# A change to a kernel

A Trainium2 kernel in raw Bass. Each change is traced through the code before it is run; then its result is given, and at the end why.

## The inputs

From the reference program:

~~~python
D_MODEL = 1024
BATCH = 1
SEQ = 256
DEPTH = 1
CHUNK = 64
N_ATTN_HEADS = 8
HEAD_DIM = 64
ATTN_WIDTH = N_ATTN_HEADS * HEAD_DIM
CONV_GROUPS = 8
CONV_WIDTH_CH = 512
CONV_K = 3
Q_BLOCK = 128
FFN_HIDDEN = int(math.ceil(8 * D_MODEL / 3 / 256) * 256)
RMS_EPS = 1e-6
_COLS = [ATTN_WIDTH, ATTN_WIDTH, ATTN_WIDTH, N_ATTN_HEADS,
         CONV_WIDTH_CH, CONV_WIDTH_CH, CONV_WIDTH_CH,
         D_MODEL, D_MODEL]
IN_COLS = sum(_COLS)
_SPLITS = list(np.cumsum(_COLS)[:-1])
MEM_LEN = 256
RET_HEADS = 4
RET_HEAD_DIM = 128
RET_WIDTH = RET_HEADS * RET_HEAD_DIM
DIFF_HEADS = 4
DIFF_HALF_DIM = 64
DIFF_V_DIM = 2 * DIFF_HALF_DIM
DIFF_WIDTH = DIFF_HEADS * DIFF_V_DIM
MIX_WIDTH = RET_WIDTH + DIFF_WIDTH
IN_COLS_2 = 4 * RET_WIDTH + 3 * DIFF_WIDTH
MEM_HEADS = 4
MEM_HEAD_DIM = D_MODEL // MEM_HEADS
D_FF = 2816
CHUNK_2 = 128
EPS = 1e-6
NEG_BIG = -1e30
_drawn_inputs = setup_inputs
def setup_inputs(seed=0):
    out = dict(first_inputs(seed))
    for name, value in second_inputs(seed + 1).items():
        if name != "x":
            out[name + "_2"] = value
    return out
def setup_inputs(seed=0):
    import zlib
    import numpy as np
    out = dict(_drawn_inputs(seed))
    spreads = {}
    factors = {'norm_ffn1_2': 8.0,
     'norm_mix_2': 4.164,
     'ret_norm_2': 8.0,
     'diff_q_norm_2': 8.0,
     'diff_k_norm_2': 8.0,
     'diff_norm_2': 64.0,
     'norm_mem_q_2': 8.0,
     'norm_mem_kv_2': 8.0,
     'mem_q_norm_2': 8.0,
     'mem_k_norm_2': 8.0,
     'norm_ffn2_2': 26.08,
     'norm_out_2': 8.384}
    for name, (base, spread) in spreads.items():
        noise = np.random.default_rng([zlib.crc32(name.encode()), seed]).standard_normal(out[name].shape)
        drawn = base * np.exp(spread * noise) if base else spread * noise
        out[name] = __import__('jax').numpy.asarray(drawn.astype(out[name].dtype))
    for name, factor in factors.items():
        out[name] = (out[name] * factor).astype(out[name].dtype)
    return out
~~~

## The kernel

This version passes the check below. Parts that the changes do not touch are left out, as marked.

~~~python
from contextlib import ExitStack
import concourse.bass as bass
from concourse import mybir
F32 = mybir.dt.float32
F32R = mybir.dt.float32r
ALU = mybir.AluOpType
ACT = mybir.ActivationFunctionType
AX = mybir.AxisListType.X
P = 128
T = 256
D = 1024
KD = D // P
HID = 2816
PAIRS = HID // (2 * P)
CH = 2048
# ... lines 16 to 22 left out
DQ, DK, DV, RQ, RK, RV, RG = 102, 104, 106, 108, 110, 112, 114
# ... lines 24 to 27 left out
BY_ACT = {V, V + 1, *range(GATE_C, BR0), *range(MEMK, MEMK + 4), MEMV[0], MEMV[0] + 1, MEMV[1], MEMV[1] + 1, DQ, DQ + 1, DK, DK + 1, RV, RV + 1, RG, RG + 1,
          DV, DV + 1, *range(MEMQ, MEMQ + 4)}
TOKEN_PAIRS = [V, *range(GATE_C, BR0, 2), MEMK, MEMK + 2, MEMV[0], MEMV[1], DQ, DK, DV, RV, RG, MEMQ, MEMQ + 2]
# ... lines 31 to 41 left out
through_banks(range(DQ, RG + 2))
# ... lines 43 to 45 left out
S_FFN0, S_FFN1, S_MIX2, S_MEMQ, S_FFN2, S_OUT = range(6)
LAST = [OUT1 + 4, FFN[0] + FFN_CHUNKS, FFN[1] + FFN_CHUNKS, OUT2 + 4, OUTM + 4, FFN[2] + FFN_CHUNKS]
BY_TOKENS = [0, 2, 1, 3]
# ... lines 49 to 57 stand in the diff
C_ID, C_ONE, C_HALVES, C_TRI, C_CAUSAL, C_END = 0, 128, 256, 384, 640, 896
def build(nc, a, out):
    with ExitStack() as ctx:
        def sb(name, shape, dt=F32):
            return ctx.enter_context(nc.sbuf_tensor(name, shape, dt))
        def sem(name):
            return ctx.enter_context(nc.semaphore(name))
# ... lines 65 to 84 left out
        q_pad = sb("q_pad", [P, 2, 4, T])
# ... lines 86 to 89 left out
        gate = sb("gate", [P, 16, T])
# ... lines 91 to 93 left out
        par = sb("par", [P, P])
        first_rows = sb("first_rows", [KD, P])
        first_gain = sb("first_gain", [P, KD])
# ... lines 97 to 105 left out
        m_n = gate[:, 8:16, :].rearrange("p a b -> p (a b)").rearrange("p (t d) -> p t d", t=2)
        mem_nat = L1[:, :, :].rearrange("p a b -> p (a b)").rearrange("p (t d) -> p t d", t=2)
        mem_T = q_pad[:, :, :, :].rearrange("p a b t -> p (a b) t")
# ... lines 109 to 119 left out
        gate_c, gate_a = (gate[:, 8 * i:8 * i + 8, :].rearrange("p a b -> p (a b)").rearrange("p (t d) -> p t d", t=2)
                          for i in range(2))
        g_s, silu, u_s, h_T = (gate[:, 2 * i:2 * i + 2, :] for i in range(4))
        sel = table[:, 0:4, :].rearrange("p a b -> p (a b)").rearrange("p (h m) -> p h m", h=8)
# ... lines 124 to 134 stand in the diff
        a_T0 = gate[:, 0:4, :]
        a_T1 = gate[:, 4:6, :].rearrange("p a b -> p (a b)").rearrange("p (h q) -> p h q", h=4)
        rg_s = [L1[:, 2 * t:2 * t + 2, :].rearrange("p a b -> p (a b)") for t in range(2)]
        ret_n = L1[:, 4:8, :].rearrange("p a b -> p (a b)").rearrange("p (t n) -> p t n", t=2)
        diff_n = L0[:, :, :].rearrange("p a b -> p (a b)").rearrange("p (t n) -> p t n", t=2)
        unused = [gate[:, 8:12, :], gate[:, 12:16, :]]
        p_mem = L1
        raw_q = gate[:, 8:16, :].rearrange("p a b -> p (a b)").rearrange("p (t n) -> p t n", t=2)
        p_memT = L0[:, :, :].rearrange("p a b -> p (a b)").rearrange("p (h k q) -> p h k q", h=2, k=2)
        ident = const[:, C_ID:C_ID + P]
# ... lines 145 to 164 left out
        bank = [x[:, i, :] for x in (up_banks, gate_banks) for i in range(2)]
        bank += [ctx.enter_context(nc.psum_tensor(f"bank{i}", [P, 512], F32))[:, :] for i in range(4, 8)]
        pair = [b.rearrange("p (a t) -> p a t", a=2) for b in bank]
        quad = [b.rearrange("p (a t) -> p a t", a=4) for b in bank]
        UP, SUM, AUX, ACC = 0, 2, 3, 4
        gate_halves, up_halves = (x[:, :, :].rearrange("p m (s t) -> p m t s", s=2) for x in (gate_banks, up_banks))
        SCORES, TURN, VALUES = (ACC, ACC + 1, UP, UP + 1), (ACC + 2, SUM, SUM, UP), (ACC + 3, AUX, AUX, UP + 1)
        TURN_Q = (SUM, AUX, ACC, ACC + 1)
        MEM_TURN = (SUM, AUX, UP, UP + 1)
# ... lines 174 to 179 stand in the diff
        gain_landed, gain_turned, gain_done = sem("gain_landed"), sem("gain_turned"), sem("gain_done")
        wf_landed, mem_landed, table_landed = sem("wf_landed"), sem("mem_landed"), sem("table_landed")
        landed = [sem(f"landed{i}") for i in range(RING)]
# ... lines 183 to 193 left out
        x_turned, x_done = sem("x_turned"), sem("x_done")
        act_hi_done, act_lo_done = sem("act_hi_done"), sem("act_lo_done")
        aux_done, aux_free = sem("aux_done"), sem("aux_free")
# ... lines 197 to 227 left out
        w_in, w_in2 = a["w_in"][0], a["w_in_2"][0]
        def wait_read(engine, c):
            key = (c, 1) if c in BLOCKS else c
            engine.wait_ge(up_free_act if key in BY_ACT else up_free, FREED[key])
# ... lines 232 to 274 left out
        def _(sp):
            def slot(c):
                return c % RING
            def free(c):
                if isinstance(c, int) and c < RING:
                    return
                sp.wait_ge(lo_done, c - RING + 1)
            def whole(c, w, col, place):
                free(c)
                sp.dma_start(stage[:, place, :].rearrange("p (k n) -> p k n", k=KD),
                             w.rearrange("(k p) n -> p k n", p=P)[:, :, bass.ds(col, 2 * P)]
                             ).then_inc(landed[place], 16)
# ... lines 287 to 291 left out
            def wholes(c, w, col, n):
                for i in range(n):
                    whole(c + i, w, col + 256 * i, slot(c + i))
            def norm_rows(name):
                sp.dma_start(gain_rows[:, :], a[name][0:1, :].to_broadcast([P, D])).then_inc(rows_landed, 16)
# ... lines 297 to 299 left out
            def feed_forward(base, w_g, g_col, w_u, u_col, w_d, between=None):
                whole(base, w_g, g_col, slot(base))
                whole(base + 1, w_u, u_col, slot(base + 1))
                with sp.Fori(0, PAIRS - 2) as t:
                    c = base + 2 + t * 3
                    whole(c, w_g, t * 256 + (g_col + 256), slot(base + 2))
                    rows(c + 1, w_d, t * 256, 2, 0, D, slot(base + 3))
                    whole(c + 2, w_u, t * 256 + (u_col + 256), slot(base + 4))
                last = base + FFN_CHUNKS - 1
                whole(last - 3, w_g, (PAIRS - 1) * 256 + g_col, slot(last - 3))
                if between is not None:
                    between(0)
                whole(last - 2, w_u, (PAIRS - 1) * 256 + u_col, slot(last - 2))
                if between is not None:
                    between(1)
                for i in range(2):
                    rows(last - 1 + i, w_d, (PAIRS - 2 + i) * 256, 2, 0, D, slot(last - 1 + i))
                    if between is not None:
                        between(2 + i)
            sp.dma_start(x_n[:, :, :], a["x"][0].rearrange("(t p) d -> p t d", p=P)).then_inc(x_landed, 16)
# ... lines 320 to 324 left out
            sp.dma_start(const[:, P:C_END], a["consts"][:, P:C_END]).then_inc(const_landed, 16)
            wholes(K, w_in, 256 * 2, 1)
            sp.dma_start(wf[:, :, :], w_in.rearrange("(k p) n -> p k n", p=P)[:, :, 1536:1544]).then_inc(wf_landed, 16)
# ... lines 328 to 342 left out
            for i in range(4):
                rows(BR0 + i, a["w_branch"][0, i % 2], 0, 4, 512 * (i // 2), 512, slot(BR0 + i))
                if i == 1:
                    sp.wait_ge(y_done, 4)
                    sp.wait_ge(z_done, 2)
# ... lines 348 to 350 left out
            sp.wait_ge(pv_done, 4)
            norm_rows("norm_mix_post")
            for j in range(4):
                rows(OUT1 + j, a["w_out"][0], 256 * j, 2, 0, D, slot(OUT1 + j))
# ... lines 355 to 358 left out
            sp.wait_ge(m_gained, 4)
            norm_rows("norm_ffn_post")
            def key_blocks(j):
                if j == 0:
                    sp.wait_ge(kscaled_done, 4)
                for tb in (2 * j, 2 * j + 1):
                    for g in range(4):
                        r = slice(32 * g, 32 * g + 32)
                        sp.dma_start(mem_T[r, :, 32 * tb:32 * tb + 32],
                                     raw_k[32 * (tb % 4):32 * (tb % 4) + 32, tb // 4, :].rearrange("i (k f) -> i k f", k=KD)[:, :, r]
                                     ).then_inc(keys_landed, 16)
            feed_forward(FFN[0], a["w_gate_up"][0], 0, a["w_gate_up"][0], HID, a["w_down"][0], key_blocks)
# ... lines 371 to 381 stand in the diff
                token_pair(MEMQ + 2 * p, a["mem_w_q_2"][0], 512 * p)
            for j in range(4):
                rows(OUTM + j, a["mem_w_o_2"][0], 256 * j, 2, 0, D, slot(OUTM + j))
            sp.wait_ge(m_gained, 8)
            sp.wait_ge(pv_done, 6)
            norm_rows("norm_out_2")
            feed_forward(FFN[2], a["ffn2_w1_2"][0], 0, a["ffn2_w3_2"][0], 0, a["ffn2_w2_2"][0])
            for j in range(2):
                sp.wait_ge(nat_done[0], j + 1)
                store(sp, 0, j)
            sp.wait_ge(last_done, 1)
            store_part(sp, 2)
            sp.wait_ge(last_done, 2)
            store_part(sp, 3)
            sp.wait_ge(stored, 80)
        @block.tensor
        def _(pe):
# ... lines 399 to 529 left out
            def turn_x(n, h):
                for p in (2 * h, 2 * h + 1):
                    for t in range(2):
                        pe.wait_ge(x_done, 4 * n + 2 * h + max(t, p % 2) + 1)
                        for m in range(2):
                            d0 = (2 * p + m) * P
                            mm = pe.transpose(pair[ACC + p][:, m, t * P:t * P + P], x_n[:, t, d0:d0 + P], ident)
                    mm.then_inc(x_turned, 1)
            def aux(n):
                if n:
                    pe.wait_ge(aux_free, n)
            def logits(g, first, bias):
                qt, b = g // 4, g % 4
                nk = P * (qt + 1)
                if qt:
                    pe.wait_ge(lg_free, first + g - 2)
# ... lines 546 to 552 stand in the diff
                            own = slice(64 * i, 64 * i + 64)
                            mm = pe.matmul(pair[ACC + b + i][:, j - b, 0:nk], sel_r[own, 2 * j + i, :],
                                           negc[own, 0:nk], start=False, stop=True)
# ... lines 556 to 561 left out
            def down_product(wh, wl, hid_hi, hid_lo, first, done=None, cleared=None, cleared_before=0, between=None, order=range(4)):
                for q in order:
                    if cleared is not None:
                        pe.wait_ge(cleared, cleared_before + q + 1)
                    if between is not None and q == 3:
                        between()
                    ts, ns = slice(q % 2 * P, q % 2 * P + P), slice(512 * (q // 2), 512 * (q // 2) + 512)
                    if order is BY_TOKENS and q == 3:
                        for at in (0, 256):
                            for k in range(2):
                                cols = slice(512 + at, 512 + at + 256)
                                to = gate_banks[:, 0, 0:256] if at else bank[ACC + q][:, 0:256]
# ... lines 574 to 579 left out
                    for k in range(2):
                        mm = three(bank[ACC + q], hid_hi[:, k, ts], hid_lo[:, k, ts], wh[:, k, ns], wl[:, k, ns],
                                   first and k == 0, done is not None and k == 1, group=False)
                    if done is not None and q < 3:
# ... lines 584 to 593 left out
            def halves_product(banks, place, ready=None, base=0, between=None, second=None):
# ... lines 595 to 599 left out
                                     start=k == 0, stop=False, skip_group_check=True)
                def low(m, k):
                    return pe.matmul(banks[:, m, T:2 * T], wl[:, k, m * P:m * P + P], act_both[:, k, 0, :],
# ... lines 603 to 611 stand in the diff
                else:
                    for k in range(KD):
                        if between is not None and k == 2:
# ... lines 615 to 621 left out
            def feed_forward(f, prep, norm, banks_before, between=None):
                base, n = FFN[f], f * PAIRS
                pe.wait_ge(lo_done, base + 1)
                aux(A_BEFORE_FFN[f])
                halves_product(gate_banks, base % RING, act_lo_done, 8 * prep, between)
                def rows():
                    factor_rows(ROWS.index(norm), ACC)
                if f < 2:
                    rows()
                pe.wait_ge(lo_done, base + 2)
                for c in banks_before:
                    wait_read(pe, c)
                halves_product(up_banks, (base + 1) % RING, second=rows if f == 2 else None)
                s = [(base + 2 + j) % RING for j in range(3)]
                def body(t, first):
                    c = base + 2 + t * 3
                    pe.wait_ge(lo_done, c + 1)
                    pe.wait_ge(gate_read, t + (n + 1))
                    halves_product(gate_banks, s[0])
                    if first:
                        pe.wait_ge(rs_done, ROWS.index(norm) + 1)
                    ffn_chunk(c + 1, f, t, first, s[1])
                    pe.wait_ge(lo_done, c + 3)
                    pe.wait_ge(up_read, t + (n + 1))
                    halves_product(up_banks, s[2])
                body(0, "first")
                with pe.Fori(1, PAIRS - 2) as t:
                    body(t, "")
                last = base + FFN_CHUNKS - 1
                pe.wait_ge(lo_done, last - 2)
                pe.wait_ge(gate_read, n + PAIRS - 1)
                halves_product(gate_banks, (last - 3) % RING)
                pe.wait_ge(lo_done, last - 1)
                pe.wait_ge(up_read, n + PAIRS - 1)
                halves_product(up_banks, (last - 2) % RING)
                ffn_chunk(last - 1, f, PAIRS - 2, "", (last - 1) % RING)
                ffn_chunk(last, f, PAIRS - 1, "last", last % RING)
                pe.wait_ge(gate_read, n + PAIRS)
# ... lines 660 to 664 left out
            pe.transpose(bank[SUM][:, 0:KD], first_rows[:, :], ident[0:KD, 0:KD]).then_inc(gain_turned, 1)
# ... lines 666 to 684 left out
            pe.transpose(bank[SUM][:, 0:P], par_rows[:, :], ident).then_inc(par_turned, 1)
# ... lines 686 to 690 left out
            mm.then_inc(aux_done, 1)
# ... lines 692 to 700 left out
            mm.then_inc(aux_done, 1)
# ... lines 702 to 707 left out
            pe.matmul(bank[AUX][:, T + P:2 * T], logf_tok[:, 1, :], tri[:, 0:P],
                      start=False, stop=True).then_inc(aux_done, 1)
            up(GC + 1, act_hi, act_lo)
            up(HC, act_hi, act_lo)
            pe.wait_ge(aux_free, A_CUM + 1)
# ... lines 713 to 737 left out
            for b in range(4):
                own = [slice(64 * i, 64 * i + 64) for i in range(2)]
# ... lines 740 to 766 left out
            def turn_merged(h):
                for p in range(2):
                    for t in range(2):
                        pe.wait_ge(merged, 2 * h + t + 1)
                        for m in range(2):
                            d0 = (4 * h + 2 * p + m) * P
                            mm = pe.transpose(pair[UP + p][:, m, t * P:t * P + P], gate_c[:, t, d0:d0 + P], ident)
# ... lines 774 to 780 left out
            for j in range(4):
                pe.wait_ge(act_lo_done, 8 + 2 * j + 2)
                s = slice(2 * j, 2 * j + 2)
# ... lines 784 to 793 left out
            feed_forward(0, 2, N_FFN0, (MEMK + 2, MEMK + 3))
# ... lines 795 to 798 left out
            feed_forward(1, 3, N_FFN1, (MEMV[0], MEMV[0] + 1))
            up_tok(MEMV[1], mix_hi, mix_lo, 0)
# ... lines 801 to 819 stand in the diff
                for h in range(4):
                    mm = pe.transpose(quad[AUX][:, h, :], k_n[t][:, h * P:h * P + P], ident)
                mm.then_inc(aux_done, 1)
            up_tok(DV, act_hi, act_lo, 0)
            turn_diff_keys(0)
# ... lines 825 to 830 stand in the diff
            pe.wait_ge(aux_free, A_DK[1] + 1)
            for g in (4, 6):
                logits(g, 8, False)
            up(RQ + 1, act_hi, act_lo)
# ... lines 835 to 843 left out
            for t in range(2):
                for h in range(4):
                    hs = slice(h * P, h * P + P)
                    mm = pe.matmul(quad[DIFF_OUT[t]][:, h, :], p_T0[:, h, t * P:t * P + P], v_tok[:, 0, hs],
                                   start=True, stop=t == 0)
                    if t:
                        mm = pe.matmul(quad[DIFF_OUT[t]][:, h, :], p_T1[:, h, :], v_tok[:, 1, hs], start=False, stop=True)
# ... lines 851 to 853 left out
            for h in range(4):
                pe.matmul(pair[ACC + h // 2][:, h % 2, :], rk_T[:, h, 0:P], rq_T[:, h, :], start=True, stop=True)
            for h in range(4):
                mm = pe.matmul(quad[ACC + 2][:, h, :], rk_T[:, h, P:T], rq_T[:, h, P:T], start=True, stop=True)
            mm.then_inc(sc_done, 1)
            for t in range(2):
# ... lines 860 to 862 left out
                else:
                    pe.wait_ge(aux_free, A_DK[1] + 1)
# ... lines 865 to 899 left out
            def turn_query(h):
                for t in range(2):
                    wait_read(pe, MEMQ + h - h % 2 + t)
                    for i in range(2):
                        n0 = (2 * h + i) * P
                        mm = pe.transpose(pair[TURN_Q[h]][:, i, t * P:t * P + P], raw_q[:, t, n0:n0 + P], ident)
                mm.then_inc(q_turned, 1)
# ... lines 907 to 918 left out
            def mem_turn(h):
                pe.wait_ge(p_done, 4 + h + 1)
                for k in range(2):
                    for t in range(2):
                        mm = pe.transpose(pair[TURN[h]][:, k, t * P:t * P + P],
                                          p_mem[:, 2 * h + t, k * P:k * P + P], ident)
                mm.then_inc(tp_done, 1)
            def mem_values(h):
# ... lines 927 to 929 left out
                for e in range(2):
                    for k in range(2):
                        d0 = (2 * h + e) * P
                        mm = pe.matmul(pair[VALUES[h]][:, e, :], v_mem[:, k, d0:d0 + P], p_memT[:, h % 2, k, :],
                                       start=k == 0, stop=k == 1)
                mm.then_inc(pv_done, 1)
            def mem_output(h):
                pe.wait_ge(mixlo_done, 8 + 2 * h + 2)
                s = slice(2 * h, 2 * h + 2)
# ... lines 939 to 943 left out
            mem_scores(0)
            mem_scores(1)
# ... lines 946 to 953 stand in the diff
            mem_scores(3)
            mem_output(0)
# ... lines 956 to 962 left out
            feed_forward(2, 6, N_FFN2, (MEMQ + 2, MEMQ + 3), between=lambda: turn_x(S_FFN2, 1))
        @block.scalar
        def _(act):
            copy, table_exp = ACT.Copy, ACT.Exp
            def hi(c):
# ... lines 968 to 971 left out
                act.activation(w_hi[:, place, :], stage[:, place, :], copy).then_inc(hi_done, 1)
            def hi_in_loop(t, first):
# ... lines 974 to 976 left out
                act.activation(w_hi[:, place, :], stage[:, place, :], copy).then_inc(hi_done, 1)
            def gained(gains, col, turned, after, blocks=range(KD)):
                for b in blocks:
                    act.wait_ge(x_turned, 4 * turned + b // 2 + 1)
                    if b == 0 and after:
                        act.wait_ge(used, after)
                    act.activation(act_hi[:, b, :], pair[ACC + b // 2][:, b % 2, :], copy,
                                   scale=gains[:, col + b:col + b + 1]).then_inc(act_hi_done, 1)
# ... lines 985 to 998 left out
            def deviation(n):
                act.wait_ge(ms_done, n + 1)
                act.activation(deviations[n], mean_sq[n], ACT.Sqrt, bias=eps, scale=1.0 / D).then_inc(std_done, 1)
            def rows_out(n, of):
                act.wait_ge(rows_done, ROWS.index(n) + 1)
                act.activation(rs[:, :], bank[of][:, 0:T], copy).then_inc(rs_done, 1)
# ... lines 1005 to 1007 left out
            def scaled_tok(c, t, to, r):
                act.activation(to, token_result(act, c, t), copy, scale=r[:, t:t + 1]).then_inc(up_free_act, 1)
# ... lines 1010 to 1018 left out
            def feed_forward(f):
                base = FFN[f]
                def hidden(t, i):
                    act.wait_ge(gate_scaled, t + (f * PAIRS + i + 1))
                    act.activation(silu, g_s, ACT.Silu).then_inc(silu_done, 1)
                def hidden_hi(t, i, after, to):
                    act.wait_ge(h_done, t + (f * PAIRS + i + 1))
                    if after is not None:
                        act.wait_ge(used, after)
                    act.activation(to, h_T, copy).then_inc(ffn_hi_done, 1)
                hidden(0, 0)
                hidden_hi(0, 0, None if f == 0 else FFN[f - 1] + FFN_CHUNKS, ffn_hi[:, :, :])
                with act.Fori(0, PAIRS - 2) as t:
                    hi_in_loop(t, base + 4)
                    hidden(t, 1)
                    hi_in_loop(t, base + 5)
                    hi_in_loop(t, base + 6)
                    hidden_hi(t, 1, t * 3 + (base + 4), ffn_hi[:, :, :])
                last = base + FFN_CHUNKS - 1
                hi(last - 1)
                hi(last)
                hidden(PAIRS - 2, 1)
                hidden_hi(PAIRS - 2, 1, None, last_hi[:, :, :])
                if last + 1 < CHUNKS:
                    hi(last + 1)
                    hi(last + 2)
            act.dma_start(ident, a["consts"][:, C_ID:C_ID + P]).then_inc(ident_landed, 16)
# ... lines 1046 to 1049 left out
            second = slice(CH // 2, CH)
# ... lines 1051 to 1053 left out
            act.activation(w_hi[:, 0, second], stage[:, 0, second], copy).then_inc(hi_done, 1)
# ... lines 1055 to 1064 left out
            act.activation(wf_hi4, wf4, copy).then_inc(wf_hi_done, 1)
# ... lines 1066 to 1075 left out
            act.activation(fe, fe, ACT.Ln, bias=1.0).then_inc(fln_done, 1)
# ... lines 1077 to 1084 left out
            act.wait_ge(aux_done, A_CUM + 1)
            act.activation(negc, bank[AUX][:, T:2 * T], copy, scale=-1.0).then_inc(negc_done, 1)
# ... lines 1087 to 1096 left out
            def conv_hi(b):
                act.wait_ge(y_done, b + 1)
                if b == 0:
                    act.wait_ge(aux_done, A_F + 1)
                act.activation(mix_hi[:, b, :], y_T[:, b % 2, :], copy).then_inc(mixhi_done, 1)
            def keep_probs(e, to):
                act.wait_ge(tp_done, e + 1)
                act.activation(to, quad[ACC + (e if e < 6 else e - 6) % 4], copy).then_inc(tp_free, 1)
# ... lines 1105 to 1128 left out
            for b in range(4):
                act.wait_ge(pv_done, b + 1)
                act.activation(mix_hi[:, 4 + b, :], pair[ACC + b][:, 0, :], copy).then_inc(mixhi_done, 1)
# ... lines 1132 to 1146 left out
            def merged_hi(b):
                act.wait_ge(merged_turned, b // 2 + 1)
                act.activation(act_hi[:, b, :], pair[UP + b // 2 % 2][:, b % 2, :], copy).then_inc(act_hi_done, 1)
# ... lines 1150 to 1158 left out
            def key_read(p, t):
# ... lines 1160 to 1166 left out
                act.activation(raw_k[:, t, 512 * p:512 * p + 512], src, copy).then_inc(up_free_act, 1)
            for b in range(KD):
# ... lines 1169 to 1174 left out
                act.activation(mix_hi[:, b, :], k_mem[:, b, :], copy,
                               scale=par[:, G_MEMKV + b:G_MEMKV + b + 1]).then_inc(mem_hi_done, 1)
# ... lines 1177 to 1210 left out
            gained(par, G_FFN1, 2, FFN[0] + FFN_CHUNKS - 2)
# ... lines 1212 to 1217 left out
            rows_out(N_FFN1, ACC)
            hi(70)
            feed_forward(1)
# ... lines 1221 to 1223 left out
            gained(par, G_MIX2, 3, FFN[1] + FFN_CHUNKS - 2)
# ... lines 1225 to 1227 left out
            hi(103)
            hi(104)
            def diff_query_in(t):
# ... lines 1231 to 1239 stand in the diff
                act.activation(k_n[t], src, copy).then_inc(up_free_act, 1)
            def diff_key_deviation(t):
                act.wait_ge(teps_done, 1)
                act.wait_ge(ksum_done, t + 1)
                s = diffk_f[:, 8 * t:8 * t + 8]
                act.activation(s, s, ACT.Sqrt, bias=diffk_eps[:, t:t + 1], scale=1.0 / 64).then_inc(kd_done, 1)
            def diff_keys(t):
                act.wait_ge(aux_done, A_DK[t] + 1)
                act.activation(k_T[:, :, t * P:t * P + P], quad[AUX], copy, scale=par[:, DKN:DKN + 1]).then_inc(aux_free, 1)
            rows_out(N_MIX2, SUM)
            hi(105)
# ... lines 1251 to 1261 stand in the diff
            for t in range(2):
                s = slice(8 * t, 8 * t + 8)
                e = act.activation(diff_f[:, s], diff_f[:, s], ACT.Sqrt, bias=diff_eps[:, t:t + 1])
# ... lines 1265 to 1281 left out
            def head_sums(bank_, t, to, place, done, function, shift=None):
                for h in range(4):
                    i = slice(4 * t + h, 4 * t + h + 1)
                    bias = 0.0 if shift is None else shift[:, i]
                    e = act.activation(place[:, h, :], quad[bank_][:, h, :], function, bias=bias, accum_out=to[:, i])
                e.then_inc(done, 1)
            def head_deviations(t, to, summed, done):
                act.wait_ge(summed, t + 1)
                s = to[:, 4 * t:4 * t + 4]
                act.activation(s, s, ACT.Sqrt, bias=eps, scale=1.0 / P).then_inc(done, 1)
# ... lines 1292 to 1300 left out
            def diff_hi(t):
# ... lines 1302 to 1304 left out
                act.activation(mix_hi[:, 4:8, t * P:t * P + P], quad[AUX], copy, scale=par[:, DIFN:DIFN + 1]).then_inc(dhi_done, 1)
# ... lines 1306 to 1312 left out
            def silu_gate(t):
                act.activation(rg_s[t], token_result(act, RG, t), ACT.Silu, scale=factors[N_MIX2][:, t:t + 1]).then_inc(up_free_act, 1)
# ... lines 1315 to 1328 left out
            for t in range(2):
                act.wait_ge(rt_done, t + 1)
                act.activation(mix_hi[:, 0:4, t * P:t * P + P], quad[UP + t], copy, scale=par[:, RETN:RETN + 1]).then_inc(rhi_done, 1)
# ... lines 1332 to 1338 left out
            def query_in(p, t):
# ... lines 1340 to 1346 left out
                act.activation(raw_q[:, t, 512 * p:512 * p + 512], src, copy).then_inc(up_free_act, 1)
# ... lines 1348 to 1354 left out
            def mem_exps(h):
                act.wait_ge(max_done, 4 + h + 1)
                for t in range(2):
                    i = 2 * h + t
                    e = act.activation(p_mem[:, i, :], pair[SCORES[h]][:, t, :], table_exp, bias=nmax[:, i:i + 1],
                                       scale=q_f[:, i:i + 1], accum_out=psum_[:, i:i + 1])
                e.then_inc(exp_done, 1)
            def mem_out(h):
                act.wait_ge(tp_done, 9 + h + 1)
                act.activation(p_memT[:, h % 2, :, :], pair[TURN[h]], copy).then_inc(tp_free, 1)
            def mem_hi(h):
# ... lines 1366 to 1368 left out
                act.activation(mix_hi[:, 2 * h:2 * h + 2, :], pair[VALUES[h]], copy).then_inc(mixhi_done, 2)
# ... lines 1370 to 1424 left out
            act.activation(deviations[N_OUT][:, 1:2], last_sums[:, 1:2], ACT.Sqrt, bias=last_sums[:, 2:3], scale=1.0 / D
# ... lines 1426 to 1428 left out
            for part in range(2):
                y = m_n[:, 1, 256 * part:256 * part + 256]
                act.activation(y, y, copy, scale=factors[N_OUT][:, 1:2]).then_inc(nat_done[1], 1)
# ... lines 1432 to 1434 left out
        def _(dve):
            steps = [0]
            def then(ins):
                steps[0] += 1
                ins.then_inc(dve_step, 1)
                dve.wait_ge(dve_step, steps[0])
            def over(r, n=2, p=slice(0, P)):
                return r[p, None, :].to_broadcast([p.stop - p.start, n, T])
            def lo(c):
                place = c % RING
                dve.wait_ge(hi_done, c + 1)
                dve.tensor_tensor(w_lo[:, place, :], stage[:, place, :], w_hi[:, place, :].bitcast(F32),
                                  ALU.subtract).then_inc(lo_done, 1)
            def lo_in_loop(t, first):
                place = first % RING
# ... lines 1450 to 1458 stand in the diff
            def mean_square(n):
                dve.wait_ge(ssq_done, 4 * n + 4)
# ... lines 1461 to 1465 left out
            def spread(n):
# ... lines 1467 to 1469 left out
                for t in range(2):
                    ins = dve.tensor_scalar(diag[:, t, :], ident, factors[n][:, t:t + 1], None, ALU.mult)
                ins.then_inc(diag_done, 1)
            def residual(s, q, scale=None):
                src, x = quarter(dve, s, q), of_x(x_n, q)
                if scale is None:
                    dve.tensor_tensor(x, src, x, ALU.add).then_inc(x_done, 1)
                else:
                    dve.scalar_tensor_tensor(x, src, scale, x, ALU.mult, ALU.add).then_inc(x_done, 1)
            def after_norm(n, s, rows):
                dve.wait_ge(rows_landed, 16 * rows)
                for q in range(4):
                    dve.wait_ge(ssq_done, 4 * n + q + 1)
                    gains = gain_rows[:, 512 * (q // 2):512 * (q // 2) + 512]
                    dve.tensor_tensor(of_x(m_n, q), quarter(dve, s, q), gains, ALU.mult).then_inc(m_gained, 1)
# ... lines 1485 to 1507 left out
            def softmax_max(tile, L, nk):
                o = 8 * (tile % 2)
                dve.wait_ge(dve_step, steps[0])
                dve.tensor_reduce(nmax[:, o:o + 8], L[:, :, 0:nk], AX, ALU.max, negate=True).then_inc(max_done, 1)
            def inverse_sums(tile):
                o = 8 * (tile % 2)
                dve.wait_ge(exp_done, tile + 1)
                then(dve.reciprocal(prec[:, o:o + 8], psum_[:, o:o + 8]))
                return o
            def read_scores(g, first):
                qt, b = g // 4, g % 4
                nk = P * (qt + 1)
                L = L1 if qt else L0
                dve.wait_ge(lg_done, first + g + 1)
                for i in range(2):
                    m = 2 * b + i
                    src = pair[ACC + b - b % 2 + i][:, b % 2, 0:nk]
                    if first == 0:
                        ins = dve.scalar_tensor_tensor(L[:, m, :], src, c_tok[:, qt, m:m + 1],
                                                       causal[:, T - nk:T], ALU.add, ALU.add)
                    else:
                        ins = dve.scalar_tensor_tensor(L[:, m, :], src, diff_f[:, 8 * qt + m:8 * qt + m + 1],
                                                       alibi[:, b, T - nk:T], ALU.mult, ALU.add)
                ins.then_inc(lg_free, 1)
                dve.wait_ge(lg_free, first + g + 1)
            def gate_sum(done):
                dve.wait_ge(used, done)
                dve.tensor_reduce(g_s, gate_halves, AX, ALU.add).then_inc(gate_read, 1)
            def feed_forward(f, extra=None):
                base = FFN[f]
                def gate_part(t, i):
                    n = f * PAIRS + i + 1
                    if i:
                        gate_sum(t * 3 + (base + 3 * i))
                    else:
                        dve.wait_ge(rs_done, (1, 2, 4)[f] + 1)
                    dve.wait_ge(gate_read, t + n)
                    dve.tensor_tensor(g_s, g_s, over(rs), ALU.mult).then_inc(gate_scaled, 1)
                def silu_part(t, i):
                    dve.wait_ge(silu_done, t + (f * PAIRS + i + 1))
                    dve.tensor_tensor(silu, silu, over(rs), ALU.mult).then_inc(silu_scaled, 1)
                def up_part(t, i, chunk, to=ffn_lo[:, :, :], of=ffn_hi[:, :, :]):
                    n = f * PAIRS + i + 1
                    dve.wait_ge(used, t * 3 + (chunk + 1))
                    dve.tensor_reduce(u_s, up_halves, AX, ALU.add).then_inc(up_read, 1)
                    dve.wait_ge(up_read, t + n)
                    dve.wait_ge(silu_scaled, t + n)
                    dve.tensor_tensor(h_T, u_s, silu, ALU.mult).then_inc(h_done, 1)
                    dve.wait_ge(ffn_hi_done, t + n)
                    dve.tensor_tensor(to, h_T, of.bitcast(F32), ALU.subtract).then_inc(ffn_lo_done, 1)
                gate_part(0, 0)
                silu_part(0, 0)
                up_part(0, 0, base + 1)
                if extra is not None:
                    extra()
                with dve.Fori(0, PAIRS - 2) as t:
                    lo_in_loop(t, base + 4)
                    gate_part(t, 1)
                    lo_in_loop(t, base + 5)
                    silu_part(t, 1)
                    lo_in_loop(t, base + 6)
                    up_part(t, 1, base + 4)
                last = base + FFN_CHUNKS - 1
                lo(last - 1)
                gate_part(PAIRS - 2, 1)
                lo(last)
                silu_part(PAIRS - 2, 1)
                up_part(PAIRS - 2, 1, base + 3, last_lo[:, :, :], last_hi[:, :, :])
                if last + 1 < CHUNKS:
                    lo(last + 1)
                    lo(last + 2)
            dve.memset(idle, 0.0).then_inc(idle_ready, 1)
            dve.wait_ge(gain_turned, 1)
            dve.tensor_copy(first_gain[:, :], bank[SUM][:, 0:KD]).then_inc(gain_done, 1)
            def half_lo(half, ready, done):
                dve.wait_ge(ready, 1)
                dve.tensor_tensor(w_lo[:, 0, half], stage[:, 0, half], w_hi[:, 0, half].bitcast(F32), ALU.subtract
# ... lines 1585 to 1591 stand in the diff
            lo(1)
            mean_square(N_X0)
            inverse(N_X0)
# ... lines 1595 to 1597 left out
            def query(c):
                src, b = result(c), 2 * (c - Q)
                dve.scalar_tensor_tensor(q_T[:, b:b + 2, :], src, 0.125, over(rs), ALU.mult, ALU.mult).then_inc(up_free, 1)
# ... lines 1601 to 1610 left out
            dve.tensor_copy(par[:, :], bank[SUM][:, 0:P]).then_inc(par_ready, 1)
            dve.wait_ge(par_ready, 1)
            dve.tensor_tensor(lam_p[0:64, 0:1], par[0:64, LAMQ:LAMQ + 1], par[0:64, LAMK:LAMK + 1], ALU.mult)
            dve.tensor_tensor(lam_p[64:P, 1:2], par[64:P, LAMQ:LAMQ + 1], par[64:P, LAMK:LAMK + 1], ALU.mult
                              ).then_inc(par_ready, 1)
            lo(6)
            dve.wait_ge(aux_done, A_F + 1)
            dve.tensor_tensor(fz, bank[AUX][:, 0:T], rs[:, :], ALU.mult).then_inc(aux_free, 1)
            dve.wait_ge(aux_free, A_F + 1)
            then(dve.tensor_scalar(fz, fz, par[:, BF:BF + 1], None, ALU.add))
# ... lines 1621 to 1625 left out
            scaled(GB + 1, gb_T[:, 2:4, :], rs, 9)
            dve.wait_ge(lamx_done, 1)
# ... lines 1628 to 1633 stand in the diff
            dve.wait_ge(aux_done, A_CUM + 1)
            dve.wait_ge(negc_done, 1)
            dve.tensor_copy(c_tok[:, :, :].rearrange("p a b -> p (a b)"), bank[AUX][:, 0:16])
            for r in (slice(32, 64), slice(96, P)):
                ins = dve.scalar_tensor_tensor(negc[r], bank[AUX][r, T:2 * T], -1.0, negc[r].bitcast(F32),
                                               ALU.mult, ALU.subtract)
            ins.then_inc(aux_free, 1)
            dve.wait_ge(aux_free, A_CUM + 1)
# ... lines 1642 to 1652 left out
            def normal(tile, L, nk):
                o = inverse_sums(tile)
                dve.tensor_tensor(L[:, :, 0:nk], L[:, :, 0:nk], prec[:, o:o + 8, None].to_broadcast([P, 8, nk]), ALU.mult
# ... lines 1656 to 1693 left out
            def merge(j):
                cols = slice(512 * (j // 2), 512 * (j // 2) + 512)
                dve.wait_ge(gates_done, 2 * j + 2)
                for t in range(2):
# ... lines 1698 to 1702 left out
                    dve.tensor_tensor(y, bank[ACC + 2 * (j % 2) + t], y, ALU.mult).then_inc(br_free, 1)
# ... lines 1704 to 1706 left out
            def merged_lo(h):
                for b in range(4 * h, 4 * h + 4):
                    dve.wait_ge(act_hi_done, 8 + b // 2 * 2 + 2)
# ... lines 1710 to 1788 left out
            def diff_key_normal(t):
                dve.wait_ge(kd_done, t + 1)
                f = diffk_f[:, 8 * t:8 * t + 8]
                then(dve.reciprocal(f, f))
# ... lines 1793 to 1800 left out
            diff_key_sums(0)
            diff_key_sums(1)
            diff_key_normal(0)
# ... lines 1804 to 1809 stand in the diff
            dve.wait_ge(diff_f_done, 1)
            for g in range(4):
# ... lines 1812 to 1815 left out
            scaled(RQ, rq_T[:, 0:2, :], rs)
# ... lines 1817 to 1822 left out
            def difference(tile, L, nk):
# ... lines 1824 to 1826 left out
                then(dve.reciprocal(odd, psum_[:, o + 1:o + 8:2]))
                then(dve.scalar_tensor_tensor(odd, even, lam, odd, ALU.mult, ALU.mult))
                for h in range(4):
                    ins = dve.scalar_tensor_tensor(L[:, 2 * h, 0:nk], L[:, 2 * h + 1, 0:nk], prec[:, o + 2 * h + 1:o + 2 * h + 2],
                                                   L[:, 2 * h, 0:nk], ALU.mult, ALU.add)
# ... lines 1832 to 1863 left out
            dve.tensor_tensor(a_T1, quad[ACC + 2], decay[:, :, 0:P], ALU.mult).then_inc(at_done, 1)
# ... lines 1865 to 1957 left out
            gained(par, G_FFN2, 6, range(0, 2))
            residual(S_FFN2, 3)
            gained(par, G_FFN2, 6, range(2, 4))
            dve.wait_ge(hi_done, 130)
            part = slice(0, CH // 2)
            dve.tensor_tensor(w_lo[:, 129 % RING, part], stage[:, 129 % RING, part], w_hi[:, 129 % RING, part].bitcast(F32), ALU.subtract)
            gained(par, G_FFN2, 6, range(4, KD))
            mean_square(N_FFN2)
            part = slice(CH // 2, CH)
            dve.tensor_tensor(w_lo[:, 129 % RING, part], stage[:, 129 % RING, part], w_hi[:, 129 % RING, part].bitcast(F32), ALU.subtract
                              ).then_inc(lo_done, 1)
            inverse(N_FFN2)
            spread(N_FFN2)
            lo(130)
            gate_sum(FFN[2] + 1)
            lo(131)
            feed_forward(2)
            dve.wait_ge(rows_landed, 48)
            def last_residual(i):
                q = BY_TOKENS[i]
                dve.wait_ge(acc_done, 3 * S_OUT + i + 1)
                x = of_x(x_n, q)
                dve.scalar_tensor_tensor(x, bank[ACC + q], 0.5, x, ALU.mult, ALU.add).then_inc(x_done, 1)
            def last_part(part):
# ... lines 1982 to 1985 left out
                else:
                    dve.wait_ge(acc_done, 3 * S_OUT + 4)
                    x, src = x_n[:, 1, 512:D], bank[ACC + 3]
                dve.scalar_tensor_tensor(x, src, 0.5, x, ALU.mult, ALU.add).then_inc(x_done, 1)
            def last_gains(i):
                q = BY_TOKENS[i]
                dve.wait_ge(x_done, 4 * S_OUT + i + 1)
                gains = gain_rows[:, 512 * (q // 2):512 * (q // 2) + 512]
                dve.tensor_tensor(of_x(m_n, q), of_x(x_n, q), gains, ALU.mult).then_inc(m_gained, 1)
# ... lines 1995 to 1998 left out
            def last_bias():
                dve.wait_ge(ssq_done, 4 * N_OUT + 4)
                then(dve.tensor_tensor(last_sums[:, 2:3], square_sums[N_OUT][:, 2:3], last_sums[:, 0:1], ALU.add))
# ... lines 2002 to 2028 left out
        def _(pool):
            steps = [0]
            def then(ins):
                steps[0] += 1
                ins.then_inc(pool_step, 1)
                pool.wait_ge(pool_step, steps[0])
# ... lines 2035 to 2085 left out
~~~

## The check

Each version is built for the chip and then run in the instruction-level simulator with its race detector on. The run must end, and the outputs must be finite and agree with the reference within bounds. A version can fail by a data race, a semaphore race, a deadlock, NaN or inf, wrong values, a read of memory that it has not written, or a refusal by the build. The simulator fills memory that was never written with NaN and refuses most reads of bytes that still belong to an earlier tile. The race detector takes semaphore waits and drains, with what follows from them, as order. Queue order serves between TensorE's matmuls and transposes, except in the row-tile case below; on another engine it does not order a compute instruction's write after an earlier compute instruction's read, whatever the distance. It also counts as data races, when nothing orders them, two engines on one PSUM bank and 32-partition quadrant, reads included; two matmuls from different row tiles of one tiling mode into one bank and quadrant; and two Pool instructions in which different Q7 cores both read or both write the same 16 partitions, the cores being counted from each operand's start partition. A wait on an engine's compute instruction covers its earlier compute instructions. Most reads of SBUF or PSUM bytes last written under another tensor's name are refused, padding included.

## Change 1, to the kernel above

~~~diff
--- before.py
+++ after.py
@@ -49,9 +49,8 @@
 N_X0, N_MEM, N_POST0, N_FFN0, N_POST1, N_FFN1, N_MIX2, N_MEMQ, N_FFN2, N_OUT = range(10)
 ROWS = [N_X0, N_FFN0, N_FFN1, N_MIX2, N_FFN2]
 A_F, A_LOGF, A_CUM = 0, 1, 2
-A_DQ = [3, 4]
-A_DK = [5, 6]
-A_BEFORE_FFN = [3, 3, 7]
+A_DK = [3, 4]
+A_BEFORE_FFN = [3, 3, 5]
 G_MIX_PRE, G_MIX_POST, G_FFN_PRE, G_FFN_POST = 0, 8, 16, 24
 G_FFN1, G_MIX2, G_MEMQ, G_MEMKV, G_FFN2 = 32, 40, 48, 56, 64
 CONV, RETN, DIFN, MQN, MKN, DQN, DKN, LAMQ, LAMK, BF = 80, 92, 93, 94, 96, 98, 99, 100, 101, 102
@@ -124,11 +123,13 @@
         sel_r = mix_hi[:, 4:8, :].rearrange("p a b -> p (a b)").rearrange("p (h m) -> p h m", h=8)
         negc = mix_lo[:, 4, :]
         q_T = q_pad[:, 0, :, :]
+        dq_blocks, q_by_tokens = (q_pad[:, i, :, :].rearrange("p a b -> p (a b)").rearrange("p (k n) -> p k n", k=8) for i in (1, 0))
         wf_hi4, wf_lo4 = (w.rearrange("p k (g n) -> p k g n", g=4)[:, :, :, 0:8] for w in (wf_hi, wf_lo))
         wf4 = wf[:, :, None, :].to_broadcast([P, KD, 4, 8])
         alibi, decay = table[:, 0:4, :], table[:, 4:8, :]
         k_sq = [gate[:, 4 + 2 * t:6 + 2 * t, :].rearrange("p a b -> p (a b)") for t in range(2)]
         raw_dq = [gate[:, 8 + 2 * t:10 + 2 * t, :].rearrange("p a b -> p (a b)") for t in range(2)]
+        raw_dq_both = gate[:, 8:12, :].rearrange("p a b -> p (a b)").rearrange("p (k n) -> p k n", k=8)
         k_n = [gate[:, 2 * t:2 * t + 2, :].rearrange("p a b -> p (a b)") for t in range(2)]
         rq_T, rk_T = gate[:, 8:12, :], gate[:, 12:16, :]
         rv_tok = [forget[:, 2 * t:2 * t + 2, :].rearrange("p a b -> p (a b)") for t in range(2)]
@@ -174,6 +175,7 @@
         DIFF_OUT, RET_OUT = (ACC + 3, SUM), (SUM, AUX)
         last_done, last_bias_done = sem("last_done"), sem("last_bias_done")
         x_landed = sem("x_landed")
+        dq_landed, dq_turned = sem("dq_landed"), sem("dq_turned")
         pool_gained = sem("pool_gained")
         const_landed, par_landed = sem("const_landed"), sem("par_landed")
         ident_landed = sem("ident_landed")
@@ -371,11 +373,21 @@
             token_pair(MEMV[0], a["mem_w_kv_2"][0], D)
             feed_forward(FFN[1], a["ffn1_w1_2"][0], 0, a["ffn1_w3_2"][0], 0, a["ffn1_w2_2"][0])
             token_pair(MEMV[1], a["mem_w_kv_2"][0], D + 512)
+            def diff_query_blocks():
+                wait_read(sp, DQ + 1)
+                for tb in range(4):
+                    for g in range(4):
+                        r = slice(32 * g, 32 * g + 32)
+                        sp.dma_start(dq_blocks[r, :, 32 * tb:32 * tb + 32], raw_dq_both[32 * tb:32 * tb + 32, :, r]
+                                     ).then_inc(dq_landed, 16)
             for c, col in ((DQ, 2048), (DK, 2560), (DV, 3072), (RQ, 0), (RK, 512), (RV, 1024), (RG, 1536)):
                 if c in TOKEN_PAIRS:
                     token_pair(c, w_in2, col)
                 else:
-                    wholes(c, w_in2, col, 2)
+                    for i in range(2):
+                        whole(c + i, w_in2, col + 256 * i, slot(c + i))
+                        if c + i == RQ:
+                            diff_query_blocks()
             for j in range(4):
                 rows(OUT2 + j, a["w_out_2"][0], (512 + 256 * j) % D, 2, 0, D, slot(OUT2 + j))
             for p in range(2):
@@ -546,7 +558,8 @@
                 for j in (b, b + 1):
                     for i in range(2):
                         own = slice(64 * i, 64 * i + 64)
-                        mm = pe.matmul(pair[ACC + b + i][:, j - b, 0:nk], q_T[own, j, qt * P:qt * P + P],
+                        q = q_T[own, j, qt * P:qt * P + P] if bias else q_by_tokens[own, 4 * qt + j, :]
+                        mm = pe.matmul(pair[ACC + b + i][:, j - b, 0:nk], q,
                                        k_T[own, j, 0:nk], start=True, stop=not bias)
                     if bias:
                         for i in range(2):
@@ -603,9 +616,9 @@
                                      start=False, stop=k == KD - 1, skip_group_check=True)
                 if ready is None:
                     for m in range(2):
-                        if m and second is not None:
-                            second()
                         for k in range(KD):
+                            if second is not None and m == 0 and k == 2:
+                                second()
                             high(m, k)
                         for k in range(KD):
                             mm = low(m, k)
@@ -801,19 +814,11 @@
             turn_x(S_MIX2, 0)
             turn_x(S_MIX2, 1)
             up_tok(MEMV[1], mix_hi, mix_lo, 1)
-            def turn_diff_queries(t):
-                wait_read(pe, DQ + t)
-                aux(A_DQ[t])
-                for h in range(4):
-                    mm = pe.transpose(quad[AUX][:, h, :], raw_dq[t][:, h * P:h * P + P], ident)
-                mm.then_inc(aux_done, 1)
             up_tok(DQ, act_hi, act_lo, 0, act_lo_done, 32)
             factor_rows(ROWS.index(N_MIX2), SUM)
             up_tok(DQ, act_hi, act_lo, 1, act_lo_done, 32)
             up_tok(DK, act_hi, act_lo, 0)
-            turn_diff_queries(0)
             up_tok(DK, act_hi, act_lo, 1)
-            turn_diff_queries(1)
             def turn_diff_keys(t):
                 pe.wait_ge(kn_done, t + 1)
                 aux(A_DK[t])
@@ -825,6 +830,7 @@
             up_tok(DV, act_hi, act_lo, 1)
             turn_diff_keys(1)
             pe.wait_ge(aux_free, A_DK[0] + 1)
+            pe.wait_ge(dq_turned, 2)
             for g in (0, 2):
                 logits(g, 8, False)
             up(RQ, act_hi, act_lo)
@@ -946,8 +952,8 @@
             up_tok(MEMQ + 2, act_hi, act_lo, 1)
             mem_turn(0)
             mem_turn(1)
+            turn_query(2)
             mem_values(0)
-            turn_query(2)
             turn_query(3)
             mem_values(1)
             mem_scores(2)
@@ -1231,9 +1237,6 @@
                 src = token_result(act, DQ, t)
                 act.activation(q_sq[t][:, :, :].rearrange("p a b -> p (a b)"), src, ACT.Square).then_inc(dqsq_done, 1)
                 act.activation(raw_dq[t], src, copy).then_inc(up_free_act, 1)
-            def diff_queries(t):
-                act.wait_ge(aux_done, A_DQ[t] + 1)
-                act.activation(q_T[:, :, t * P:t * P + P], quad[AUX], copy, scale=par[:, DQN:DQN + 1]).then_inc(aux_free, 1)
             def diff_key_in(t):
                 src = token_result(act, DK, t)
                 act.activation(k_sq[t], src, ACT.Square).then_inc(ksq_done, 1)
@@ -1251,11 +1254,9 @@
             diff_query_in(0)
             diff_query_in(1)
             hi(106)
-            diff_queries(0)
             hi(107)
             diff_key_in(0)
             diff_key_in(1)
-            diff_queries(1)
             diff_key_deviation(0)
             diff_key_deviation(1)
             act.wait_ge(dqsum_done, 1)
@@ -1450,9 +1451,9 @@
                 dve.wait_ge(hi_done, t * 3 + (first + 1))
                 dve.tensor_tensor(w_lo[:, place, :], stage[:, place, :], w_hi[:, place, :].bitcast(F32),
                                   ALU.subtract).then_inc(lo_done, 1)
-            def gained(gains, col, prep, blocks=range(KD)):
+            def gained(gains, col, prep, blocks=range(KD), pairs=True):
                 for b in blocks:
-                    dve.wait_ge(act_hi_done, 8 * prep + b // 2 * 2 + 2)
+                    dve.wait_ge(act_hi_done, 8 * prep + (b // 2 * 2 + 2 if pairs else b + 1))
                     dve.scalar_tensor_tensor(act_lo[:, b, :], pair[ACC + b // 2][:, b % 2, :], gains[:, col + b:col + b + 1],
                                              act_hi[:, b, :].bitcast(F32), ALU.mult, ALU.subtract
                                              ).then_inc(act_lo_done, 1)
@@ -1585,7 +1586,7 @@
                                   ).then_inc(done, 1)
             dve.wait_ge(half_landed, 16)
             dve.tensor_copy(w_hi[:, 0, 0:CH // 2], stage[:, 0, 0:CH // 2]).then_inc(half_hi_done, 1)
-            gained(first_gain, 0, 0, range(0, 6))
+            gained(first_gain, 0, 0, range(0, 6), False)
             half_lo(slice(0, CH // 2), half_hi_done, half_lo_done)
             gained(first_gain, 0, 0, range(6, KD))
             half_lo(slice(CH // 2, CH), hi_done, lo_done)
@@ -1628,6 +1629,7 @@
             then(dve.tensor_tensor(lam, lam_e[:, 1:2], lam_e[:, 0:1], ALU.subtract))
             then(dve.tensor_scalar(lam, lam, -LAM_INIT, None, ALU.add))
             then(dve.tensor_scalar(par[:, DIFN:DIFN + 1], par[:, DIFN:DIFN + 1], 1.0 - LAM_INIT, None, ALU.mult))
+            then(dve.tensor_tensor(par[:, DKN:DKN + 1], par[:, DKN:DKN + 1], par[:, DQN:DQN + 1], ALU.mult))
             dve.wait_ge(aux_done, A_LOGF + 1)
             dve.tensor_copy(logf_tok[:, :, :].rearrange("p t q -> p (t q)"), bank[AUX][:, 0:2 * P]).then_inc(aux_free, 1)
             scaled(GC, z_T[:, 0:2, 2:T + 2], rs, 10)
@@ -1804,6 +1806,10 @@
             diff_key_normal(1)
             dve.wait_ge(dqdev_done, 1)
             dve.reciprocal(diff_f, diff_f).then_inc(diff_f_done, 1)
+            dve.wait_ge(dq_landed, 16 * 16)
+            for i in range(2):
+                dve.transpose(q_by_tokens[:, 4 * i:4 * i + 4, :].rearrange("p a t -> p (a t)"),
+                              dq_blocks[:, 4 * i:4 * i + 4, :].rearrange("p a t -> p (a t)")).then_inc(dq_turned, 1)
             lo(108)
             lo(109)
             dve.wait_ge(table_landed, 80)
~~~

### Trace

1. The diff, hunk by hunk.
   - `A_DQ` goes; `A_DK` becomes [3, 4] and `A_BEFORE_FFN` [3, 3, 5] (counts of `aux_done`, `aux_free`).
   - New views: `dq_blocks` = q_pad[:,1], `q_by_tokens` = q_pad[:,0], `raw_dq_both` = gate[:,8:12].
   - New semaphores `dq_landed`, `dq_turned`.
   - SP issues sixteen block DMAs after loading chunk `RQ`.
   - `logits` takes `q_by_tokens` when `bias` is false.
   - `halves_product` calls `second` inside m == 0, at k == 2.
   - `turn_diff_queries` (PE, bank AUX) and ACT's `diff_queries` are removed.
   - PE waits `dq_turned` 2 before the second-layer logits.
   - `turn_query(2)` moves ahead of `mem_values(0)`.
   - DVE's `gained` gains `pairs`; the first call, blocks 0 to 5, passes False (banks ACC to ACC+2, `act_hi_done`).
   - DVE multiplies `par[:, DKN]` by `par[:, DQN]`.
   - DVE transposes `dq_blocks` into `q_by_tokens`.

2. AUX counts. Uses 0 to 2 are F, LOGF and CUM; with the query turns gone the two key turns are uses 3 and 4. `aux(A_DK[0])` waits `aux_free` 3, and ACT's `diff_keys(0)` waits `aux_done` 4, which is the fourth increment. After both turns `aux_free` is 5, as `A_BEFORE_FFN[2]` says. The counts agree.

3. Waits that left with `turn_diff_queries`: `wait_read(pe, DQ + t)` and `aux`. Can `turn_diff_keys(0)` now run before ACT reads DQ? It waits `kn_done` 1. That value needs ACT's `diff_key_in(0)`, which stands after both `diff_query_in` calls on ACT. The order is therefore kept for the key turn. The bank waits inside `up_tok` are left out.

4. Index map of the new path. `raw_dq_both[token, 4t+h, d]` joins `raw_dq[0]` (gate 8:10) and `raw_dq[1]` (gate 10:12), 512 columns each. For tb = 0, g = 0 the DMA puts token i, feature f at partition i, column f; for tb = 3, g = 3 it puts token 96+i, feature 96+f at partition 96+i, column 96+f. VectorE transposes independent 32×32 blocks, so the result is partition 32g+f, column 32tb+i: feature by token. `q_by_tokens[own, 4 * qt + j, :]` then reads head j of token tile qt. The DMA shapes are [32, 8, 32] on both sides, partitions in dim 0, fp32 to fp32. This is right.

5. Ordering of that path. SP's `wait_read(sp, DQ + 1)` waits on `up_free_act`, which follows the copy into `raw_dq[1]` and covers `raw_dq[0]`. DVE waits `dq_landed` for 16 × 16 = 256, the total of sixteen DMAs, so no partial count is trusted; the Trainium skill's DMA page says that only the full count means landed data. PE waits `dq_turned` 2 before g = 0. `scaled(RQ, rq_T[:, 0:2, :], rs)` overwrites gate 8:10, but stands on DVE after the `dq_landed` wait, so the DMA reads are over.

6. Could `dq_blocks` overwrite something live? q_pad[:,1] also belongs to `mem_T`, whose consumption led to `k_mem` before DQ. The definition of `q_sq` is left out, so whether it shares these bytes cannot be shown.

7. Does the SP wait close a cycle? The place pattern with t * 3 makes the ring a divisor of 3. SP has issued chunks 102 to 108 when it waits. DQ needs 102 and 103, and the block DMAs need nothing later. Chunk 109 follows them, and DVE takes `lo(108)` after the transposes. No cycle shows in the printed lines.

8. `par[:, DKN]` scales the keys by feature partition, and the queries lost the `DQN` scale by the same partition. The score is a sum over features, so the product is equal. `then` orders the write on DVE, and the key read comes far later.

9. `second` in `halves_product`: PE reaches `factor_rows` for N_FFN2 after two `high` products. It follows `pe.wait_ge(lo_done, base + 2)`, whose `lo(130)` stands after `spread(N_FFN2)` on DVE, so the diagonal has been issued first. It targets ACC, while the open sums are in `up_banks`. No fault here.

10. `turn_query(2)` writes bank ACC, also `SCORES[0]`. `mem_turn(0)` has waited `p_done` 5, after ACT's exponentials of head 0, so the bank is read out. The ACT order between `query_in` and the memory outputs is largely left out.

11. Now `gained(first_gain, 0, 0, range(0, 6), False)`. ACT's printed `gained` reads `pair[ACC + b // 2][:, b % 2, :]`, and DVE's reads the same expression. Each `bank` is one [P, 512] fp32 PSUM bank of 2 KiB, so blocks 0 and 1 are its two halves: 256 columns each, all 128 partitions, one bank.
    - Formerly b = 0 waited `act_hi_done` 2, b = 2 waited 4, b = 4 waited 6: both ACT reads of the bank were complete.
    - Now b = 0 waits 1, b = 2 waits 3, b = 4 waits 5.

12. Does anything keep ACT off the bank meanwhile? For b = 1 ACT waits `x_turned` 4·0 + 0 + 1, the count already met for b = 0, then issues its read of `pair[ACC][:, 1, :]`. It waits for nothing from DVE. DVE at `act_hi_done` 1 reads `pair[ACC][:, 0, :]` in its `scalar_tensor_tensor`. The two reads are unordered, in the same bank and in all four quadrants. The Trainium skill's PSUM page counts a ScalarE read with a VectorE read there as a collision, even at disjoint columns. The same holds for blocks 2/3 in ACC+1 and 4/5 in ACC+2. The even blocks are the exposed ones; for odd b the new wait equals the old.

13. ACT's own first call is among the left-out lines (1046 to 1064). The `act_hi_done` count and DVE's operand fit the printed helper. An extra wait there on DVE between blocks would be needed to close the conflict, and nothing printed gives one.

14. Weighing. The query path by DMA and 32×32 transpose holds in layout, order and counts as far as it is printed. The pair wait in `gained` was what kept ACT and DVE off one bank, and dropping it leaves ACT's read of block 1 unordered with DVE's read of block 0 near the start of the kernel, ahead of all the other changed code. The forecast is a data race reported as a PSUM bank conflict.

Verdict before the run: it fails with a data race (chance of passing: 8 in 100).

### Result

The version failed with a data race.

~~~text
PsumBankConflict: PSUM bank conflict (core 0): DVE READ(bank4) and the earlier Activation READ(bank4) both use PSUM bank 4, partitions 0-31, and nothing orders them: the earlier instruction is Activation instruction #5 and engine DVE is only synchronized with Activation instructions through #4.
Prior Instruction I-4056 : ACT Activation wait:S[x_turned]>=1 out=[dt.float32r@act_both_set+512:[[4096, 128], [1, 256]]] in=[dt.float32@bank4_set+256:[[512, 128], [1, 256]], 0, dt.float32@first_gain_set+1:[[8, 128], [1, 1]], 0] func=ActivationFunctionType.Copy  update:S[act_hi_done]++1
Current Instruction I-5024 : DVE TensorScalarPtr wait:S[act_hi_done]>=1 out=[dt.float32r@act_both_set+256:[[4096, 128], [1, 256]]] in=[dt.float32@bank4_set:[[512, 128], [1, 256]], dt.float32@first_gain_set:[[8, 128], [1, 1]], dt.float32@act_both_set:[[4096, 128], [1, 256]]] op0=AluOpType.mult reverse0=False op1=AluOpType.subtract reverse1=False apply_transpose=False is_tensor_scalar_addr=False is_scalar_tensor_tensor=True is_tensor_tensor_scan=False negate_second_output=False  update:S[act_lo_done]++1
~~~

## Trying a fix

Steps 11 and 12 found this fault. Activation instruction #5 is the read of `bank4_set+256`, block 1; DVE's read of `bank4_set`, block 0, waits only `act_hi_done` 1, hence the order through #4. A repair can restore the wait for 2, 4 and 6 at the even blocks, by taking the `False` argument out.

~~~diff
--- before.py
+++ after.py
@@ -1452,7 +1452,7 @@
                 dve.tensor_tensor(w_lo[:, place, :], stage[:, place, :], w_hi[:, place, :].bitcast(F32),
                                   ALU.subtract).then_inc(lo_done, 1)
-            def gained(gains, col, prep, blocks=range(KD), pairs=True):
+            def gained(gains, col, prep, blocks=range(KD)):
                 for b in blocks:
-                    dve.wait_ge(act_hi_done, 8 * prep + (b // 2 * 2 + 2 if pairs else b + 1))
+                    dve.wait_ge(act_hi_done, 8 * prep + b // 2 * 2 + 2)
                     dve.scalar_tensor_tensor(act_lo[:, b, :], pair[ACC + b // 2][:, b % 2, :], gains[:, col + b:col + b + 1],
                                              act_hi[:, b, :].bitcast(F32), ALU.mult, ALU.subtract
@@ -1587,5 +1587,5 @@
             dve.wait_ge(half_landed, 16)
             dve.tensor_copy(w_hi[:, 0, 0:CH // 2], stage[:, 0, 0:CH // 2]).then_inc(half_hi_done, 1)
-            gained(first_gain, 0, 0, range(0, 6), False)
+            gained(first_gain, 0, 0, range(0, 6))
             half_lo(slice(0, CH // 2), half_hi_done, half_lo_done)
             gained(first_gain, 0, 0, range(6, KD))
~~~

With `pairs` gone, DVE reads banks ACC to ACC+2 only after both ACT reads of each bank, as in the version that passed. Counts of `act_hi_done` and `act_lo_done` stay the same, and ACT's first six blocks do not wait on DVE in the printed helper. The remaining risk is a second fault hidden behind this early one: the query path's bytes, shared with `mem_T` and perhaps `q_sq`, or the moved `second` and `turn_query(2)`. The trace found these sound as far as printed. Chance of passing: 77 in 100.

The patched version passed the check.

The run confirms the cause and the restored waits for block pairs under the check; it was not run on a chip. The patch cures the fault and gives up one part of the change, DVE's start on an even block while ACT reads the odd one. No other printed call of `gained` passes `False`. "The trace found these sound as far as printed" is false of `q_sq` and `turn_query(2)`: steps 6 and 10 left them open.

## Why change 1 failed

Two engines may not access one PSUM bank and quadrant at once, reads with reads included, even at disjoint columns. The rule is in the check and in the Trainium skill's PSUM page. Before the change the pair wait protected these lines: both ACT reads of a bank were complete when DVE began. That page measured such reads as an error with mostly wrong data, so a run on the chip would go wrong whenever the reads overlap.

The trace in hindsight. The forecast was right, and for the real cause: steps 11 and 12 decided it. Their numbers recount correctly (waits 1, 3, 5 against 2, 4, 6), and the message's `x_turned>=1` matches step 12.

Step 9 is false where it says "whose `lo(130)` stands after `spread(N_FFN2)`". `FFN[2]` is 128, since `lo(131)` is followed by `lo_in_loop(t, base + 4)`. So `base + 2` is 130, met by the split low part of chunk 129, which stands before `inverse(N_FFN2)` and `spread(N_FFN2)`. No printed wait orders the diagonal; one could stand in `factor_rows`, whose body is left out.

Steps 3, 6, 10 and 13 rested partly on left-out lines. The message settles step 13 for blocks 0 and 1. The patched version keeps the query path, the moved `second` and the moved `turn_query(2)`, so its pass settles the doubts about them for the check only.

To carry over. When a semaphore wait is loosened from per pair to per block, check whether the blocks of a pair share a PSUM bank: no two engines may access one bank and quadrant unordered, two reads at disjoint columns included.
